# A change to a kernel

A Trainium2 kernel in raw Bass. Each change is traced through the code before it is run; then its result is given, and at the end why.

## The inputs

From the reference program:

~~~python
D_MODEL = 1024
BATCH = 1
SEQ = 512
DEPTH = 1
CHUNK = 64
Q_BLOCK = 128
FOX_HEADS = 8
FOX_HEAD_DIM = 64
FOX_WIDTH = FOX_HEADS * FOX_HEAD_DIM
DIFF_HEADS = 4
DIFF_HEAD_DIM = 64
DIFF_V_DIM = 2 * DIFF_HEAD_DIM
DIFF_WIDTH = DIFF_HEADS * DIFF_V_DIM
N_BRANCH = 2
IN_COLS = 3 * FOX_WIDTH + FOX_HEADS + 3 * DIFF_WIDTH + N_BRANCH * D_MODEL
N_GROUPS = 4
EXPERTS_PER_GROUP = 8
N_EXPERTS = N_GROUPS * EXPERTS_PER_GROUP
TOP_K_EXPERT = 2
D_EXPERT = D_MODEL // 2
MOE_BLOCK = 128
EPS = 1e-6
MIX_WIDTH = D_MODEL
NSA_WIDTH = MIX_WIDTH // 2
NSA_HEAD_DIM = 64
NSA_HEADS = NSA_WIDTH // NSA_HEAD_DIM
NSA_KV_HEADS = 2
NSA_GROUP = NSA_HEADS // NSA_KV_HEADS
NSA_KV_WIDTH = NSA_KV_HEADS * NSA_HEAD_DIM
CMP_STRIDE = 16
CMP_BLOCK = 2 * CMP_STRIDE
CMP_HIDDEN = 4 * NSA_HEAD_DIM
SEL_BLOCK = 64
N_SELECT = 16
WINDOW = 512
FORCED_SCORE = 1.0e4
MLSTM_WIDTH = MIX_WIDTH - NSA_WIDTH
MLSTM_HEADS = 4
MLSTM_V_DIM = MLSTM_WIDTH // MLSTM_HEADS
MLSTM_QK_DIM = MLSTM_V_DIM // 2
def setup_inputs(seed=0):
    out = dict(first_inputs(seed))
    for name, value in second_inputs(seed + 1).items():
        if name != "x":
            out[name + "_2"] = value
    return out
def setup_inputs(seed=0):
    import zlib
    import numpy as np
    out = dict(_drawn_inputs(seed))
    spreads = {}
    factors = {'lam_q1': 8.0,
     'g_subln': 2.99,
     'b_group': 6.534,
     'b_expert': 4.48,
     'g_final': 3.643,
     'cmp_pos_k_2': 64.0,
     'cmp_pos_v_2': 7.589,
     'conv_b_2': 6.98,
     'mlstm_norm_2': 3.799,
     'mix_norm_post_2': 3.595,
     'xattn_norm_pre_2': 4.37,
     'mem_norm_2': 2.757,
     'xattn_norm_post_2': 16.22,
     'ffn_norm_pre_2': 12.398,
     'ffn_norm_post_2': 24.637}
    for name, (base, spread) in spreads.items():
        noise = np.random.default_rng([zlib.crc32(name.encode()), seed]).standard_normal(out[name].shape)
        drawn = base * np.exp(spread * noise) if base else spread * noise
        out[name] = __import__('jax').numpy.asarray(drawn.astype(out[name].dtype))
    for name, factor in factors.items():
        out[name] = (out[name] * factor).astype(out[name].dtype)
    return out
~~~

## The kernel

This version passes the check below. Parts that the changes do not touch are left out, as marked.

~~~python
from contextlib import ExitStack
from itertools import chain
import numpy as np
import concourse.bass as bass
from concourse import mybir
F32 = mybir.dt.float32
FR = mybir.dt.float32r
U32 = mybir.dt.uint32
ALU = mybir.AluOpType
ACT = mybir.ActivationFunctionType
AX = mybir.AxisListType.X
NEG = -1.0e30
EPS = 1e-6
LAM_INIT = 0.8 - 0.6
CAP = 64
# ... lines 16 to 20 left out
PCOL = {}
# ... lines 22 to 26 left out
        PCOL[name] = (at, at + n)
        at += n
    return at
NPAR = param_layout()
CCOL = {"ident": (0, 128), "causal": (128, 256), "ones": (256, 384)}
NCON = 384
# ... lines 33 to 52 left out
            self.sems[name] = self.ctx.enter_context(self.nc.semaphore(name.replace(" ", "_")))
# ... lines 54 to 79 left out
    def ends(self, stage):
        return [("end", stage, e) for e in ("pe", "ve", "se", "ge") if ("end", stage, e) in self.table]
def build(nc, io):
    with ExitStack() as ctx:
        S = Signals(nc, ctx)
# ... lines 85 to 93 left out
        Sf, Sr = both("split", 8192)
        Hf, Hr = both("h", 8192)
        OT, OTr = both("ot", 4096)
        junk = sb("junk", 2048)
        con = sb("con", NCON)
        par = sb("par", NPAR)
# ... lines 100 to 118 left out
        def carve(at, n):
            assert at + n <= NA, (at, n)
            return arena[:, KC + at:KC + at + n]
# ... lines 122 to 124 left out
        def thirds(ap, k):
            return ap.rearrange("p (k n) -> p k n", k=k)
        ident, ones = C("ident"), C("ones")
        X3 = thirds(X[:, :], 4)
        Hh, Hl = thirds(Hr[:, 0:4096], 8), thirds(Hr[:, 4096:8192], 8)
        H2 = (Hh, Hl)
        OT3 = thirds(OT[:, :], 8)
        sw_hi, sw_lo = OTr[:, 3072:3360], OTr[:, 3360:3648]
        halves = [junk[:, 0:1024], junk[:, 1024:2048]]
        TQ = [tq[:, 0:512], tq[:, 512:1024]]
# ... lines 135 to 138 left out
        entries, pieces, jobs = [], [], {}
# ... lines 140 to 146 left out
        def dense(job, name, c0, n, kc=8, k0=0, mode="F", group=None):
# ... lines 148 to 159 left out
        for job, c0 in (("dq", 1544), ("dk", 2056), ("dv", 2568), ("fq", 0), ("fk", 512), ("fv", 1024)):
            dense(job, "w_in", c0, 512, group="g")
        for job, c0 in (("ga0", 3080), ("ga1", 3592), ("gb0", 4104), ("gb1", 4616)):
# ... lines 163 to 219 left out
        def piece(p):
            e, ks, cs, _, _ = pieces[p]
# ... lines 222 to 225 left out
        eps_t, zero_t = small(1), small(1)
# ... lines 227 to 231 left out
        dv = thirds(carve(4096, 2048), 4)
        T4 = thirds(carve(6144, 2048), 4)
        NB1 = [(carve(6144 + 1024 * i, 512), carve(6656 + 1024 * i, 512)) for i in range(2)]
        SR1 = [carve(8192 + 512 * i, 512) for i in range(4)]
# ... lines 236 to 241 stand in the diff
        fqT, fkT, fv = thirds(X[:, 0:2048], 4), thirds(X[:, 2048:4096], 4), thirds(OT[:, 0:2048], 4)
        dout = thirds(OT[:, 2048:4096], 4)
        gaT, gbT = thirds(carve(0, 4096), 8), thirds(carve(4096, 4096), 8)
# ... lines 245 to 268 left out
        NSA = [(p, i, br) for p in range(4) for i, br in [(None, 0)] + [(i, br) for i in range(4) for br in (1, 2)]]
# ... lines 270 to 272 left out
        norm_small = {n: (small(4), small(4)) for n in ("g_mix", "g_moe", "mix_pre", "mem", "x_pre", "ffn_pre")}
        post_small = {n: (small(8), small(4), small(4)) for n in ("mix_post", "x_post", "ffn_post")}
# ... lines 275 to 365 left out
        gpost = carve(0, 1024)
        ypost = thirds(carve(1024, 4096), 4)
        scr = [carve(o, 512) for o in (11264, 11776)]
        memt = thirds(carve(9216, 2048), 2)
        xk, xv, xq = thirds(carve(7168, 2048), 8), thirds(carve(9216, 2048), 2), thirds(carve(0, 4096), 8)
        spots = [carve(o, 512) for o in (4096, 4608, 5120, 5632, 6144, 6656, 11264, 11776)]
        SR4, PT4 = spots[0:5], spots[5:8]
# ... lines 373 to 380 stand in the diff
            pe_at, ve_at, se_at, ge_at, sp_at = (S.sees(e) for e in ("pe", "ve", "se", "ge", "sp"))
            where, holder, held, turn, pool = {}, [None] * 8, set(), {}, [RING]
# ... lines 383 to 398 left out
            def bank(*key):
                return PS[where[key]]
# ... lines 401 to 408 left out
            def vstep(ins, *events):
                own[0] += 1
                ins.then_inc(*ve_done("vector step", ("vstep", own[0]), *events))
                for w in ve_at(("vstep", own[0])):
                    ve.wait_ge(*w)
            def sstep(ins, *events):
                own[1] += 1
                ins.then_inc(*se_done("scalar step", ("sstep", own[1]), *events))
                for w in se_at(("sstep", own[1])):
                    se.wait_ge(*w)
# ... lines 419 to 428 left out
            def sp_load(e):
                view, src = entries[e]
                sp.dma_start(view(SLOT[place[e]]), src).then_inc(
                    *sp_done(f"weights in place {place[e]}", ("load", e), by=16))
# ... lines 433 to 442 left out
            def ve_lead_to(p):
                while led[0] <= p:
                    n = led[0]
                    led[0] += 1
                    e, ks, cs, last, _ = pieces[n]
                    hi, lo = piece(n)
                    for w in ve_at(("high", n)):
                        ve.wait_ge(*w)
                    ve.tensor_tensor(lo, loaded(e)[:, ks, cs], hi.bitcast(F32), ALU.subtract).then_inc(
                        *ve_done("weights low", ("low", n), *([("entry used", e)] if last else [])))
            def se_lead_to(p):
                while led[1] <= p:
                    n = led[1]
                    led[1] += 1
                    e, ks, cs, _, _ = pieces[n]
                    hi, lo = piece(n)
                    for w in se_at(("load", e), *([("piece used", n - 2)] if n > 1 else [])):
                        se.wait_ge(*w)
                    se.copy(hi, loaded(e)[:, ks, cs]).then_inc(*se_done("weights high", ("high", n)))
            def ve_lead(p):
                ve_lead_to(next_of_group(p))
            def se_lead(p):
                se_lead_to(next_of_group(p))
# ... lines 466 to 486 left out
            def beats_C(job, x, banks=None):
                for i, p in enumerate(jobs[job]):
                    hi, lo = piece(p)
                    for t in range(4):
# ... lines 491 to 496 left out
                        it.then_inc(*pe_done("products", ("prod", job, 4 * i + t),
# ... lines 498 to 522 left out
            def pe_F(job, x, kc, after=(), n=512, tick=no_tick):
                for w in pe_at(*after):
                    te.wait_ge(*w)
# ... lines 526 to 532 stand in the diff
                for i, p in enumerate(names):
                    hi, lo = piece(p)
                    if early is not None:
                        for w in pe_at(*early[i]):
                            te.wait_ge(*w)
                    for t in range(nt):
                        ps = take(job, t, hold=True) if i == 0 else bank(job, t)
                        for w in pe_at(("low", p)):
                            te.wait_ge(*w)
                        ts = slice(128 * t, 128 * t + 128)
                        for k in range(4):
                            it = mm3(ps[:, :], [a[:, 4 * i + k, ts] for a in x], (hi[:, k, :], lo[:, k, :]),
                                     i == k == 0, i == len(names) - 1 and k == 3)
                        used = [("piece used", p)] if t == nt - 1 else []
# ... lines 547 to 552 stand in the diff
                        tick()
                for t in range(nt):
                    tick()
            def walk_F(lead, job, cols, done, tick=no_tick):
# ... lines 557 to 561 left out
            def walk_T(lead, job, done, nt=4, tick=no_tick):
                for i, p in enumerate(jobs[job]):
                    lead(p)
                    if i == 0 and len(jobs[job]) > 1:
                        tick()
                for t in range(nt):
                    done(t)
                    tick()
            def ve_keep(job, dst_of, scale=None, every=2):
                def done(c):
                    if c % every == 0:
                        dst = dst_of(c)
                        for w in ve_at(("prod", job, c)):
                            ve.wait_ge(*w)
                        src = bank(job, c)[:, 0:dst.shape[-1]]
                        it = ve.tensor_copy(dst, src) if scale is None else \
                            ve.tensor_scalar(dst, src, scale, None, ALU.mult)
                        it.then_inc(*ve_done("vector copies", ("kept", job, c), ("free", job, c)))
                return done
            def se_keep(job, dst_of, scale=None):
                def done(c):
                    if c % 2:
                        dst = dst_of(c)
                        for w in se_at(("prod", job, c)):
                            se.wait_ge(*w)
                        src = bank(job, c)[:, 0:dst.shape[-1]]
# ... lines 588 to 592 left out
            def norm_tasks(nt):
                out = [("square", t) for t in range(nt)] + [("root", 0), ("norm", 0)]
                for t in range(nt):
                    out += ([("norm", t + 1)] if t + 1 < nt else []) + [("flip", t, 0), ("flip", t, 1)]
                return out
            def normed(nm, nt=4):
                return [("normlow", nm, t, half) for t in range(nt) for half in range(2)]
            def pe_norm(nm, what, t, half=0):
                if what == "flip":
                    ps = take("norm", nm, t, half)
                    for w in pe_at(("normed", nm, t)):
                        te.wait_ge(*w)
                    for k in range(4):
                        kk = 4 * half + k
                        it = te.transpose(ps[:, 128 * k:128 * k + 128], halves[t % 2][:, 128 * kk:128 * kk + 128],
                                          ident)
                    it.then_inc(*pe_done("tiles turned", ("turned", nm, t, half)))
            def se_norm(nm, src3, nt, dst, what, t, half=0):
                ssq, rstd = norm_small[nm]
                if what == "square":
                    if t > 1:
                        for w in se_at(("sq", nm, t - 2)):
                            se.wait_ge(*w)
                    se.activation(halves[t % 2], src3[:, t, :], ACT.Square, accum_out=ssq[:, t:t + 1]).then_inc(
                        *se_done("squares", ("sq", nm, t)))
                elif what == "root":
                    for w in se_at(("sq", nm, nt - 1), ("eps",)):
                        se.wait_ge(*w)
                    se.activation(rstd[:, 0:nt], ssq[:, 0:nt], ACT.Sqrt, bias=eps_t, scale=1.0 / 1024.0).then_inc(
                        *se_done("roots", ("root", nm)))
                elif what == "flip":
                    for w in se_at(("gained", nm, t, half)):
                        se.wait_ge(*w)
                    se.copy(dst[0][:, 4 * half:4 * half + 4, 128 * t:128 * t + 128], thirds(TQ[half], 4)).then_inc(
                        *se_done("tokens high", ("normhigh", nm, t, half)))
            def ve_norm(nm, src3, nt, dst, what, t, half=0, stored=None):
                ssq, rstd = norm_small[nm]
                if what == "root":
                    for w in ve_at(("root", nm)):
                        ve.wait_ge(*w)
                    vstep(ve.reciprocal(rstd[:, 0:nt], rstd[:, 0:nt]))
                elif what == "norm":
                    if t > 1:
                        for w in ve_at(("turned", nm, t - 2, 1), *([(stored, t - 2)] if stored else [])):
                            ve.wait_ge(*w)
# ... lines 638 to 657 stand in the diff
                    for w in ge_at(("normhigh", nm, t, 0)):
                        ge.wait_ge(*w)
                    ge.tensor_tensor(lo, thirds(TQ[0], 4), hi.bitcast(F32), ALU.subtract).then_inc(
                        *ge_done("tokens low by pool", ("normlow", nm, t, 0)))
            def se_small(src, n, name):
                se.copy(sw_hi[:, 0:n], src).then_inc(*se_done("small weights high", ("small high", name)))
            def ve_small(src, n, name):
                for w in ve_at(("small high", name)):
                    ve.wait_ge(*w)
                ve.tensor_tensor(sw_lo[:, 0:n], src, sw_hi[:, 0:n].bitcast(F32), ALU.subtract).then_inc(
                    *ve_done("small weights low", ("small", name)))
            def ve_softmax(key, scores, sc, cell, segs):
                for j, (o, w_, tab) in enumerate(segs):
                    vstep(ve.tensor_tensor_reduce(
                        out=sc[:, o:o + w_], in0=scores[:, o:o + w_], in1=tab, scale=1.0,
                        scalar=NEG if j == 0 else cell[:, j - 1:j], op0=ALU.add, op1=ALU.max,
                        accum_out=cell[:, j:j + 1]), *([("free",) + key] if j == len(segs) - 1 else []))
# ... lines 675 to 677 left out
            def se_softmax(key, sc, cell, n):
                for w in se_at(("max",) + key):
                    se.wait_ge(*w)
                se.activation(sc[:, 0:n], sc[:, 0:n], ACT.Exp, bias=cell[:, 3:4], accum_out=cell[:, 4:5]).then_inc(
                    *se_done("powers", ("exp",) + key))
            def pe_turn(key, sc, chunks):
# ... lines 684 to 688 left out
                it.then_inc(*pe_done("scores turned", ("turned",) + key))
# ... lines 690 to 735 left out
            def se_row(key, h, tab, freed):
                for w in se_at(("row", key, h), *freed):
                    se.wait_ge(*w)
                se.copy(tab[0], bank("row", key, h)[:, :]).then_inc(
# ... lines 740 to 745 left out
            def se_high(src, hi, key, c):
                se.copy(hi, src).then_inc(*se_done("tokens high", ("hi8", key, c)))
            def ve_low(src, hi, lo, key, c):
                for w in ve_at(("hi8", key, c)):
                    ve.wait_ge(*w)
                ve.tensor_tensor(lo, src, hi.bitcast(F32), ALU.subtract).then_inc(
                    *ve_done("tokens low", ("lo8", key, c)))
            def ge_low(src, hi, lo, key, c):
                for w in ge_at(("hi8", key, c)):
                    ge.wait_ge(*w)
                ge.tensor_tensor(lo, src, hi.bitcast(F32), ALU.subtract).then_inc(
# ... lines 757 to 763 left out
            def ge_split8(src3, hi, lo, key):
                for c in range(1, 8, 2):
                    ge_low(src3[:, c, :], hi[:, c, :], lo[:, c, :], key, c)
            def split8(key, part=slice(0, 8)):
                return [("lo8", key, c) for c in range(8)[part]]
            def sp_start():
# ... lines 770 to 820 stand in the diff
                    ps = take("forget")
                    for w in pe_at(("small", "ff")):
                        te.wait_ge(*w)
# ... lines 824 to 826 left out
                    it.then_inc(*pe_done("products", ("forget",)))
                elif what == "lambda":
# ... lines 829 to 831 left out
                    mm(ps[:, 0:2], con[0:64, 256:384], lp[0:64, :], True, True).then_inc(
# ... lines 833 to 1204 left out
                    src = bass.AP(io["par"].tensor, io["par"].offset + a + c, [[8 * NPAR, 16], [NPAR, 8]])
# ... lines 1206 to 1341 left out
                    *ge_done(f"{x_sem}rows in place {b % 2}", ("rows", b), by=16))
# ... lines 1343 to 1384 left out
                ve.tensor_tensor(HDT[b % 2][:, 0:m], HID[b % 2][:, 0:m], bank("up", b, 1)[:, 0:m], ALU.mult).then_inc(
                    *ve_done(f"{sig}hidden", ("hid", b), ("free", "up", b, 1)))
# ... lines 1387 to 1500 left out
                ve.tensor_copy(UP, bank("up", b, 1)[:, :]).then_inc(*ve_done("up rows", ("u", b), ("free", "up", b, 1)))
# ... lines 1502 to 1513 left out
                vstep(ve.tensor_reduce(hid_f, value, AX, ALU.add), ("free", "fold", b, 1))
# ... lines 1515 to 2353 left out
            def ve_ml():
# ... lines 2355 to 2357 left out
                for part, u in steps(16, 3, 4):
# ... lines 2359 to 2366 left out
                    if part == "B":
                        for w in ve_at(("ms", u), ("mw", u)):
                            ve.wait_ge(*w)
                        vstep(ve.tensor_tensor_reduce(out=sc[:, 0:n], in0=bank("ms", u)[:, 0:n], in1=sc[:, 0:n],
                                                      scale=0.125, scalar=0.0, op0=ALU.mult, op1=ALU.add,
                                                      accum_out=cell[:, 0:1]), ("free", "ms", u))
# ... lines 2373 to 2386 left out
            def sp_gain(nm, after):
                for w in sp_at(*after):
                    sp.wait_ge(*w)
                sp.dma_start(gpost, io[nm].partition_broadcast(128)).then_inc(
                    *sp_done("row gains", ("gain", nm), by=16))
            def pe_post(job, key, tick):
# ... lines 2393 to 2415 stand in the diff
                for w in ve_at(("psq", nm, 7)):
                    ve.wait_ge(*w)
                ve.tensor_tensor(ss, sq[:, 0:4], sq[:, 4:8], ALU.add).then_inc(*ve_done("square sums", ("psum", nm)))
                for w in ve_at(("proot", nm)):
                    ve.wait_ge(*w)
                vstep(ve.reciprocal(rs, rs))
            def se_begin(nm):
                _, ss, rs = post_small[nm]
                for w in se_at(("psum", nm)):
# ... lines 2425 to 2437 stand in the diff
            def pe_wout():
                tick = ticker(norm_tasks(2), lambda *task: pe_norm("mem", *task))
# ... lines 2440 to 2450 left out
            def se_wout():
                for w in se_at(*S.ends("ml")):
                    se.wait_ge(*w)
                for c in range(4, 8):
                    src, hi, _ = mix_part(c)
# ... lines 2456 to 2494 left out
            def ve_cross():
                def task(what, t, half=0):
                    if what == "begin":
# ... lines 2498 to 2504 stand in the diff
            def se_cross():
                def task(what, t, half=0):
                    if what == "begin":
# ... lines 2508 to 2553 left out
            def ve_xa():
# ... lines 2555 to 2557 left out
                for part, u in steps(16, 3, 4):
# ... lines 2559 to 2577 left out
                    elif part == "E" and i == 3:
                        for w in ve_at(("mixed", "xt", u, 0)):
                            ve.wait_ge(*w)
                        ve.tensor_copy(OT3[:, 2 * h, :], bank("xo", h, 0)[:, :]).then_inc(
                            *ve_done("vector copies", ("xout", h, 0), ("free", "xo", h, 0)))
                S.close("ve", "xa")
            def se_xa():
# ... lines 2585 to 2587 left out
                for part, u in steps(16, 3, 4):
# ... lines 2589 to 2595 left out
                    if part == "B":
                        for w in se_at(("max", "xs", u), *([("turned", "xt", u - 5)] if u > 4 else [])):
                            se.wait_ge(*w)
                        se.activation(SR4[u % 5][:, 0:256], bank("xs", u)[:, 0:256], ACT.Exp, bias=cell[:, 1:2],
                                      accum_out=cell[:, 2:3]).then_inc(
# ... lines 2601 to 2603 left out
                    elif part == "E" and i == 3:
                        for w in se_at(("mixed", "xt", u, 1)):
                            se.wait_ge(*w)
# ... lines 2607 to 2651 stand in the diff
            def ff_rows(c):
                return 4 if c < 5 else 2
            def split_a(c):
                return [a[:, 0:512 * ff_rows(c)].rearrange("p (k n) -> p k n", k=ff_rows(c)) for a in AS[c % 2]]
            def sp_ffn():
                for w in sp_at(*S.ends("ffn in")):
                    sp.wait_ge(*w)
                sp.dma_start(gffn, io["ffn_post"].partition_broadcast(128)).then_inc(
# ... lines 2660 to 2664 left out
                for t in range(4):
                    for w in sp_at(("xplus", "ffn_post", t)):
                        sp.wait_ge(*w)
                    sp.dma_start(io["out"][128 * t:128 * t + 128, :], X3[:, t, :]).then_inc(
# ... lines 2669 to 2672 left out
            def pe_ffn():
# ... lines 2674 to 2682 left out
                for c in range(6):
                    ah, al = split_a(c)
                    for m, p in enumerate(jobs[f"fd{c}"]):
# ... lines 2686 to 2688 left out
                        for t in range(4):
                            ts = slice(128 * t, 128 * t + 128)
                            for half in range(2):
                                hs = slice(512 * half, 512 * half + 512)
# ... lines 2693 to 2699 stand in the diff
                for c in range(6):
                    def times(m):
                        d = aT[:, 4 * c + m, :]
# ... lines 2703 to 2707 left out
                    walk_F(ve_lead, f"fu{c}", ff_cols(c), times)
                for c in range(6):
                    for p in jobs[f"fd{c}"]:
# ... lines 2711 to 2724 stand in the diff
                    def gate(m):
                        for w in se_at(("prod", f"fg{c}", m)):
                            se.wait_ge(*w)
# ... lines 2728 to 2751 stand in the diff
                    hi, lo = split_a(c)
                    for w in ge_at(("a high", c)):
                        ge.wait_ge(*w)
                    ge.tensor_tensor(lo, aT[:, 4 * c:4 * c + n, :], hi.bitcast(F32), ALU.subtract).then_inc(
# ... lines 2756 to 2843 left out
        S.table, S.live = S.fresh, True
# ... lines 2845 to 2857 left out
    con = np.zeros((128, NCON), np.float32)
# ... lines 2859 to 2869 left out
    sel = np.zeros((8, 8, 128), np.float32)
# ... lines 2871 to 2891 left out
    con, rcon, sel, db, bucket = constants()
# ... lines 2893 to 2898 left out
    par = np.concatenate([
        cols(g["g_mix"]), cols(g["b_gate"]), cols(g["g_subln"]), cols(g["g_moe"]), cols(g["mix_norm_pre_2"]),
        cols(g["xattn_norm_pre_2"]), cols(g["mem_norm_2"]), cols(g["ffn_norm_pre_2"]), cols(g["mlstm_norm_2"]),
        cols(g["conv_b_2"]), cw, cols(g["cmp_pos_k_2"]), cols(g["cmp_pos_v_2"]), rows(g["b_fgate"]), rows(gb2[0]),
        rows(gb2[1])], 1)
# ... lines 2904 to 2922 left out
def kernel(**inputs):
# ... lines 2924 to 2926 left out
    arrays, io = {}, {}
    for name, a in host_arrays(inputs).items():
        arrays[f"in_{name}"] = a
        io[name] = nc.dram_tensor(f"in_{name}", a.shape, mybir.dt.from_np(a.dtype), kind="ExternalInput").ap()
    io["out"] = nc.dram_tensor("out_0", (512, 1024), F32, kind="ExternalOutput").ap()
    io["hd"] = nc.dram_tensor("hd", (512, 1024), F32, kind="Internal").ap()
    io["yd"] = nc.dram_tensor("yd", (1024, 1024), F32, kind="Internal").ap()
    io["vd"] = nc.dram_tensor("vd", (8, 128, 1024), F32, kind="Internal").ap()
# ... lines 2935 to 2937 left out
~~~

## The check

Each version is built for the chip and then run in the instruction-level simulator with its race detector on. The run must end, and the outputs must be finite and agree with the reference within bounds. A version can fail by a data race, a semaphore race, a deadlock, NaN or inf, wrong values, a read of memory that it has not written, or a refusal by the build. The simulator fills memory that was never written with NaN and refuses most reads of bytes that still belong to an earlier tile.

## Change 1, to the kernel above

~~~diff
--- before.py
+++ after.py
@@ -236,6 +236,7 @@
         PT1 = [junk[:, 0:512], junk[:, 512:1024]]
         rows = carve(10240, 1024)
         sel = carve(11264, 1024)[0:8, :]
+        first_squares = carve(9216, 1024)
         frow, ftmp = rows[0:8, 0:512], rows[0:8, 512:1024]
         fz, zr = carve(8192, 1024)[0:8, 0:512], carve(8192, 1024)[0:8, 512:1024]
         diag = C("causal").rearrange("p (o n) -> p o n", o=1).broadcast_to([128, 4, 128])
@@ -373,8 +374,10 @@
         mem_m1, mem_m2 = (thirds(OTr[:, 2048 * i:2048 * i + 2048], 8) for i in range(2))
         aT = thirds(carve(0, 22 * 512), 22)
         gffn = carve(11264, 1024)
-        yffn = thirds(Sf[:, 0:4096], 4)
-        AS = [(Hr[:, 4096 * i:4096 * i + 2048], Hr[:, 4096 * i + 2048:4096 * i + 4096]) for i in range(2)]
+        last_buffer = (len(pieces) - 1) % 2
+        yffn = thirds(Sf[:, 4096 - 4096 * last_buffer:8192 - 4096 * last_buffer], 4)
+        AS = [(a[:, 0:2048], a[:, 2048:4096]) for a in (OTr, Hr)]
+        post_squares = carve(7168, 1024)
         def program(live):
             te, ve, se, ge, sp = (nc.tensor, nc.vector, nc.scalar, nc.gpsimd, nc.sync) if live else [Blank()] * 5
             pe_done, ve_done, se_done, ge_done, sp_done = (S.of(e) for e in ("pe", "ve", "se", "ge", "sp"))
@@ -526,7 +529,7 @@
                 for whole in beats_F(job, x, kc, n):
                     if whole:
                         tick()
-            def pe_T(job, x, after=(), nt=4, tick=no_tick, early=None):
+            def pe_T(job, x, after=(), nt=4, tick=no_tick, early=None, behind=None):
                 for w in pe_at(*after):
                     te.wait_ge(*w)
                 names = jobs[job]
@@ -547,6 +550,8 @@
                         if i == len(names) - 1:
                             it.then_inc(*pe_done("products", ("prod", job, t), *used))
                             give(job, t)
+                            if behind is not None:
+                                behind(t)
                         elif used:
                             it.then_inc(*pe_done("products", *used))
                     if i == 0 and len(names) > 1:
@@ -638,20 +643,51 @@
                     ve.tensor_scalar(halves[t % 2], src3[:, t, :], rstd[:, t:t + 1], None, ALU.mult).then_inc(
                         *ve_done("tiles scaled", ("normed", nm, t)))
                 elif what == "flip":
-                    a, _ = PCOL[nm]
-                    gain = par[:, a + 4 * half:a + 4 * half + 4].rearrange("p (k o) -> p k o", o=1)\
-                        .broadcast_to([128, 4, 128])
-                    for w in ve_at(("turned", nm, t, half), ("par",), *([("normlow", nm, t - 1, half)] if t else [])):
-                        ve.wait_ge(*w)
-                    ve.tensor_tensor(thirds(TQ[half], 4), thirds(bank("norm", nm, t, half)[:, :], 4), gain,
-                                     ALU.mult).then_inc(
-                        *ve_done("tiles gained", ("gained", nm, t, half), ("free", "norm", nm, t, half)))
+                    ve_gain(nm, t, half)
                     if half:
-                        hi, lo = (d[:, 4:8, 128 * t:128 * t + 128] for d in dst)
-                        for w in ve_at(("normhigh", nm, t, 1)):
-                            ve.wait_ge(*w)
-                        ve.tensor_tensor(lo, thirds(TQ[1], 4), hi.bitcast(F32), ALU.subtract).then_inc(
-                            *ve_done("tokens low", ("normlow", nm, t, 1)))
+                        ve_norm_low(nm, dst, t)
+            def ve_gain(nm, t, half):
+                a, _ = PCOL[nm]
+                gain = par[:, a + 4 * half:a + 4 * half + 4].rearrange("p (k o) -> p k o", o=1)\
+                    .broadcast_to([128, 4, 128])
+                for w in ve_at(("turned", nm, t, half), ("par",), *([("normlow", nm, t - 1, half)] if t else [])):
+                    ve.wait_ge(*w)
+                ve.tensor_tensor(thirds(TQ[half], 4), thirds(bank("norm", nm, t, half)[:, :], 4), gain,
+                                 ALU.mult).then_inc(
+                    *ve_done("tiles gained", ("gained", nm, t, half), ("free", "norm", nm, t, half)))
+            def ve_norm_low(nm, dst, t):
+                hi, lo = (d[:, 4:8, 128 * t:128 * t + 128] for d in dst)
+                for w in ve_at(("normhigh", nm, t, 1)):
+                    ve.wait_ge(*w)
+                ve.tensor_tensor(lo, thirds(TQ[1], 4), hi.bitcast(F32), ALU.subtract).then_inc(
+                    *ve_done("tokens low", ("normlow", nm, t, 1)))
+            def se_tile_root(nm, src, t, out):
+                ssq, rstd = norm_small[nm]
+                sstep(se.activation(out, src, ACT.Square, accum_out=ssq[:, t:t + 1]))
+                for w in se_at(("eps",)):
+                    se.wait_ge(*w)
+                se.activation(rstd[:, t:t + 1], ssq[:, t:t + 1], ACT.Sqrt, bias=eps_t, scale=1.0 / 1024.0).then_inc(
+                    *se_done("tile roots", ("tile root", nm, t)))
+            def ve_tile_recip(nm, t):
+                _, rstd = norm_small[nm]
+                for w in ve_at(("tile root", nm, t)):
+                    ve.wait_ge(*w)
+                vstep(ve.reciprocal(rstd[:, t:t + 1], rstd[:, t:t + 1]), ("tile recip", nm, t))
+            def se_tile_scale(nm, src, t):
+                _, rstd = norm_small[nm]
+                for w in se_at(("tile recip", nm, t), *([("turned", nm, t - 2, 1)] if t > 1 else [])):
+                    se.wait_ge(*w)
+                se.activation(halves[t % 2], src, ACT.Copy, scale=rstd[:, t:t + 1]).then_inc(
+                    *se_done("tiles scaled by scalar", ("normed", nm, t)))
+            def pe_flip(nm, t):
+                for half in range(2):
+                    pe_norm(nm, "flip", t, half)
+            def se_tile_high(nm, dst, t):
+                for half in range(2):
+                    se_norm(nm, None, 4, dst, "flip", t, half)
+            def ve_tile_gains(nm, t):
+                for half in range(2):
+                    ve_gain(nm, t, half)
             def ge_norm(nm, dst, what, t, half=0):
                 if what == "flip" and half == 0:
                     hi, lo = (d[:, 0:4, 128 * t:128 * t + 128] for d in dst)
@@ -770,51 +806,73 @@
                 for t in range(4):
                     sp.dma_start(X3[:, t, :], io["x"][128 * t:128 * t + 128, :]).then_inc(
                         *sp_done(f"x tile {t}", ("x", t), by=16))
-                sp.dma_start(con[:, :], io["con"]).then_inc(*sp_done("constants", ("con",), by=16))
-                sp.dma_start(par[:, :], io["par"]).then_inc(*sp_done("parameters", ("par",), by=16))
+                    if t == 0:
+                        sp.dma_start(con[:, :], io["con"]).then_inc(*sp_done("constants", ("con",), by=16))
+                        sp.dma_start(par[:, :], io["par"]).then_inc(*sp_done("parameters", ("par",), by=16))
+                sp_load(0)
                 sp.dma_start(wff, io["w_ff"]).then_inc(*sp_done("forget weights", ("wff",), by=16))
                 sp.dma_start(lamv[0:64, :], io["lam"]).then_inc(*sp_done("lambdas", ("lam",), by=16))
                 sp.dma_start(oh, io["bucket"]).then_inc(*sp_done("buckets", ("oh",), by=16))
                 sp.dma_start(rl, io["relT"]).then_inc(*sp_done("biases", ("rl",), by=16))
-                for e in range(3):
+                for e in (1, 2):
                     sp_load(e)
+                sp.dma_start(sel, io["sel"]).then_inc(*sp_done("selectors", ("sel",), by=16))
+                sp.dma_start(T4, io["dbias"].rearrange("p (h n) -> p h n", h=4)).then_inc(
+                    *sp_done("distance biases", ("T4",), by=16))
                 for w in sp_at(("vr", 0), ("vr", 1)):
                     sp.wait_ge(*w)
                 sp.dma_start(io["vd"], vr.rearrange("h (o n) -> h o n", o=1).broadcast_to([8, 128, 1024])).then_inc(
                     *sp_done("bias rows stored", ("vd",), by=16))
-                sp.dma_start(sel, io["sel"]).then_inc(*sp_done("selectors", ("sel",), by=16))
-                sp.dma_start(T4, io["dbias"].rearrange("p (h n) -> p h n", h=4)).then_inc(
-                    *sp_done("distance biases", ("T4",), by=16))
             def pe_start():
+                for w in pe_at(("con",)):
+                    te.wait_ge(*w)
+                for t in range(4):
+                    pe_flip("g_mix", t)
                 for half in range(2):
                     ps = take("vr", half)
                     for w in pe_at(("oh",), ("rl",)):
                         te.wait_ge(*w)
                     mm(ps[0:8, :], rl, oh[:, 512 * half:512 * half + 512], True, True).then_inc(
                         *pe_done("rows", ("vrow", half)))
-                for w in pe_at(("con",)):
-                    te.wait_ge(*w)
-                for task in norm_tasks(4):
-                    pe_norm("g_mix", *task)
             def ve_start():
                 ve.memset(eps_t, EPS).then_inc(*ve_done("vector step", ("eps",)))
                 ve.memset(zero_t, 0.0)
+                def scale(t):
+                    ve_tile_recip("g_mix", t)
+                    ve_norm("g_mix", X3, 4, H2, "norm", t)
+                scale(0)
+                scale(1)
+                for t in range(4):
+                    ve_tile_gains("g_mix", t)
+                    if 0 < t < 3:
+                        ve_tile_recip("g_mix", t + 1)
+                    ve_norm_low("g_mix", H2, t)
+                    if t == 2:
+                        ve_lead_to(0)
                 for half in range(2):
                     for w in ve_at(("vrow", half)):
                         ve.wait_ge(*w)
                     ve.tensor_copy(vr[:, 512 * half:512 * half + 512], bank("vr", half)[0:8, :]).then_inc(
                         *ve_done("vector copies", ("vr", half), ("free", "vr", half)))
-                for task in norm_tasks(4):
-                    ve_norm("g_mix", X3, 4, H2, *task)
             def se_start():
-                for task in norm_tasks(4):
-                    if task[0] == "square":
-                        for w in se_at(("x", task[1])):
-                            se.wait_ge(*w)
-                    se_norm("g_mix", X3, 4, H2, *task)
+                for w in se_at(("eps",)):
+                    se.wait_ge(*w)
+                sstep(se.activation(norm_small["g_mix"][1][:, 3:4], eps_t, ACT.Sqrt))
+                def root(t):
+                    for w in se_at(("x", t)):
+                        se.wait_ge(*w)
+                    se_tile_root("g_mix", X3[:, t, :], t, first_squares)
+                for t in range(4):
+                    root(t)
+                for t in range(4):
+                    se_tile_high("g_mix", H2, t)
+                    if 0 < t < 3:
+                        se_tile_scale("g_mix", X3[:, t + 1, :], t + 1)
+                    if t == 1:
+                        se_lead_to(0)
             def ge_start():
-                for task in norm_tasks(4):
-                    ge_norm("g_mix", H2, *task)
+                for t in range(4):
+                    ge_norm("g_mix", H2, "flip", t)
             EARLY = [("forget",), ("forget sum",), ("lambda",)]
             def pe_early(what):
                 if what == "forget":
@@ -2393,23 +2451,28 @@
                 early = [split8(key, slice(0, 4)), split8(key, slice(4, 8))]
                 for half in range(2):
                     pe_T(f"{job}{half}", H2, tick=tick, early=early if half == 0 else [(), ()])
+            def ve_rows_gain(job, nm, half, t):
+                c = slice(512 * half, 512 * half + 512)
+                for w in ve_at(("prod", f"{job}{half}", t), ("gain", nm)):
+                    ve.wait_ge(*w)
+                ve.tensor_tensor(ypost[:, t, c], bank(f"{job}{half}", t)[:, :], gpost[:, c], ALU.mult).then_inc(
+                    *ve_done("rows times gains", ("y", nm, half, t), ("free", f"{job}{half}", t)))
+            def se_rows_square(job, nm, half, t):
+                sq, _, _ = post_small[nm]
+                m = 4 * half + t
+                for w in se_at(("prod", f"{job}{half}", t), *([("psq", nm, m - 2)] if m > 1 else [])):
+                    se.wait_ge(*w)
+                se.activation(scr[t % 2], bank(f"{job}{half}", t)[:, :], ACT.Square, accum_out=sq[:, m:m + 1]).then_inc(
+                    *se_done("squares", ("psq", nm, m), ("free", f"{job}{half}", t)))
             def ve_post(job, nm, tick):
                 for half in range(2):
                     def keep(t):
-                        for w in ve_at(("prod", f"{job}{half}", t)):
-                            ve.wait_ge(*w)
-                        ve.tensor_copy(ypost[:, t, 512 * half:512 * half + 512], bank(f"{job}{half}", t)[:, :]).then_inc(
-                            *ve_done("vector copies", ("y", nm, half, t), ("free", f"{job}{half}", t)))
+                        ve_rows_gain(job, nm, half, t)
                     walk_T(ve_lead, f"{job}{half}", keep, tick=tick)
             def se_post(job, nm, tick):
-                sq, _, _ = post_small[nm]
                 for half in range(2):
                     def square(t):
-                        m = 4 * half + t
-                        for w in se_at(("y", nm, half, t), *([("psq", nm, m - 2)] if m > 1 else [])):
-                            se.wait_ge(*w)
-                        se.activation(scr[t % 2], ypost[:, t, 512 * half:512 * half + 512], ACT.Square,
-                                      accum_out=sq[:, m:m + 1]).then_inc(*se_done("squares", ("psq", nm, m)))
+                        se_rows_square(job, nm, half, t)
                     walk_T(se_lead, f"{job}{half}", square, tick=tick)
             def ve_begin(nm):
                 sq, ss, rs = post_small[nm]
@@ -2425,13 +2488,28 @@
                     se.wait_ge(*w)
                 se.activation(rs, ss, ACT.Sqrt, bias=eps_t, scale=1.0 / 1024.0).then_inc(
                     *se_done("roots", ("proot", nm)))
-            def ve_finish(nm, y, gain, t):
+            def ve_finish(nm, y, t):
                 _, _, rs = post_small[nm]
-                for w in ve_at(("gain", nm)):
-                    ve.wait_ge(*w)
-                vstep(ve.scalar_tensor_tensor(y[:, t, :], y[:, t, :], rs[:, t:t + 1], gain, ALU.mult, ALU.mult))
-                ve.tensor_tensor(X3[:, t, :], X3[:, t, :], y[:, t, :], ALU.add).then_inc(
+                ve.scalar_tensor_tensor(X3[:, t, :], y[:, t, :], rs[:, t:t + 1], X3[:, t, :], ALU.mult, ALU.add).then_inc(
                     *ve_done("x added", ("xplus", nm, t)))
+            def ve_tile_bias(nm, a, b):
+                sq, bias, _ = post_small[nm]
+                for w in ve_at(*[("psq", nm, t) for t in range(a, b)]):
+                    ve.wait_ge(*w)
+                ve.tensor_scalar(bias[:, a:b], sq[:, a:b], 1.0 / 1024.0, EPS, ALU.mult, ALU.add).then_inc(
+                    *ve_done("root biases", *[("pbias", nm, t) for t in range(a, b)]))
+            def se_post_root(nm, t):
+                sq, bias, rs = post_small[nm]
+                for w in se_at(("psq", nm, 4 + t), ("pbias", nm, t)):
+                    se.wait_ge(*w)
+                se.activation(rs[:, t:t + 1], sq[:, 4 + t:5 + t], ACT.Sqrt, bias=bias[:, t:t + 1],
+                              scale=1.0 / 1024.0).then_inc(*se_done("roots", ("proot", nm, t)))
+            def ve_tile_finish(nm, y, t):
+                _, _, rs = post_small[nm]
+                for w in ve_at(("proot", nm, t)):
+                    ve.wait_ge(*w)
+                vstep(ve.reciprocal(rs[:, t:t + 1], rs[:, t:t + 1]))
+                ve_finish(nm, y, t)
             def sp_wout():
                 sp_gain("mix_post", S.ends("ml"))
                 sp_used_jobs("wout0", "wout1")
@@ -2498,7 +2576,7 @@
                         ve_begin("mix_post")
                     else:
                         if what == "square":
-                            ve_finish("mix_post", ypost, gpost, t)
+                            ve_finish("mix_post", ypost, t)
                         ve_norm("x_pre", X3, 4, H2, what, t, half)
                 consume_cross(ve_lead, ve_keep, ticker(CROSS, task))
                 S.close("ve", "cross in")
@@ -2607,45 +2685,90 @@
                         se.copy(OT3[:, 2 * h + 1, :], bank("xo", h, 1)[:, :]).then_inc(
                             *se_done("scalar copies", ("xout", h, 1), ("free", "xo", h, 1)))
                 S.close("se", "xa")
-            FFN_IN = [("begin", 0)] + norm_tasks(4)
             def sp_xo():
                 sp_used_jobs("xq1")
                 sp_gain("x_post", S.ends("xa"))
                 sp_used_jobs("xo0", "xo1")
             def pe_xo():
                 pe_post("xo", "xo", no_tick)
-                for task in FFN_IN:
-                    pe_norm("ffn_pre", *task)
+                for t in range(4):
+                    pe_flip("ffn_pre", t)
                 S.close("pe", "ffn in")
             def ve_xo():
                 for w in ve_at(*S.ends("xa")):
                     ve.wait_ge(*w)
                 ve_split8(OT3, Hh, Hl, "xo")
-                ve_post("xo", "x_post", no_tick)
-                ve_begin("x_post")
-                for task in norm_tasks(4):
-                    if task[0] == "square":
-                        ve_finish("x_post", ypost, gpost, task[1])
-                    ve_norm("ffn_pre", X3, 4, H2, *task)
+                walk_T(ve_lead, "xo0", lambda t: ve_rows_gain("xo", "x_post", 0, t))
+                ve_tile_bias("x_post", 0, 4)
+                for p in jobs["xo1"]:
+                    ve_lead(p)
+                ve_lead_to(jobs["fg0"][0])
+                def gain(t):
+                    ve_rows_gain("xo", "x_post", 1, t)
+                def finish(t):
+                    ve_tile_finish("x_post", ypost, t)
+                gain(0)
+                gain(1)
+                finish(0)
+                gain(2)
+                finish(1)
+                ve_tile_recip("ffn_pre", 0)
+                gain(3)
+                finish(2)
+                ve_tile_recip("ffn_pre", 1)
+                ve_tile_gains("ffn_pre", 0)
+                finish(3)
+                ve_norm_low("ffn_pre", H2, 0)
+                ve_tile_recip("ffn_pre", 2)
+                ve_tile_gains("ffn_pre", 1)
+                ve_tile_recip("ffn_pre", 3)
+                ve_norm_low("ffn_pre", H2, 1)
+                for t in (2, 3):
+                    ve_tile_gains("ffn_pre", t)
+                    ve_norm_low("ffn_pre", H2, t)
                 S.close("ve", "ffn in")
             def se_xo():
                 for w in se_at(*S.ends("xa")):
                     se.wait_ge(*w)
                 se_split8(OT3, Hh, "xo")
-                se_post("xo", "x_post", no_tick)
-                se_begin("x_post")
-                for task in norm_tasks(4):
-                    for w in se_at(*([("xplus", "x_post", task[1])] if task[0] == "square" else
-                                     [("prod", "xo1", 3)] if task[0] == "flip" else [])):
+                walk_T(se_lead, "xo0", lambda t: se_rows_square("xo", "x_post", 0, t))
+                for p in jobs["xo1"]:
+                    se_lead(p)
+                se_lead_to(jobs["fg0"][0])
+                def root(t):
+                    se_rows_square("xo", "x_post", 1, t)
+                    se_post_root("x_post", t)
+                def root2(t):
+                    for w in se_at(("xplus", "x_post", t)):
                         se.wait_ge(*w)
-                    se_norm("ffn_pre", X3, 4, H2, *task)
+                    se_tile_root("ffn_pre", X3[:, t, :], t, post_squares)
+                def scale(t):
+                    se_tile_scale("ffn_pre", X3[:, t, :], t)
+                root(0)
+                root(1)
+                root2(0)
+                root(2)
+                root2(1)
+                scale(0)
+                root(3)
+                root2(2)
+                scale(1)
+                for w in se_at(("prod", "xo1", 3)):
+                    se.wait_ge(*w)
+                se_tile_high("ffn_pre", H2, 0)
+                root2(3)
+                scale(2)
+                se_tile_high("ffn_pre", H2, 1)
+                scale(3)
+                se_tile_high("ffn_pre", H2, 2)
+                se_tile_high("ffn_pre", H2, 3)
                 S.close("se", "ffn in")
             def ge_xo():
                 for w in ge_at(*S.ends("xa")):
                     ge.wait_ge(*w)
                 ge_split8(OT3, Hh, Hl, "xo")
-                for task in norm_tasks(4):
-                    ge_norm("ffn_pre", H2, *task)
+                for t in range(4):
+                    ge_norm("ffn_pre", H2, "flip", t)
                 S.close("ge", "ffn in")
             def ff_cols(c):
                 return 512 if c < 5 else 256
@@ -2693,7 +2816,10 @@
                                 for k in range(2):
                                     it = mm3(bank("ffn", t, half)[:, :], (ah[:, 2 * m + k, ts], al[:, 2 * m + k, ts]),
                                              (wh[:, k, hs], wl[:, k, hs]), c == m == k == 0, c == 5 and k == 1)
-                        it.then_inc(*pe_done("products", ("piece used", p), ("a used", c), ("ffn", c)))
+                                if c == 5:
+                                    it.then_inc(*pe_done("products", ("ffn", t, half)))
+                        if c < 5:
+                            it.then_inc(*pe_done("products", ("piece used", p), ("a used", c)))
             def ve_ffn():
                 for w in ve_at(*S.ends("ffn in")):
                     ve.wait_ge(*w)
@@ -2711,14 +2837,23 @@
                         ve_lead(p)
                 for t in range(4):
                     for half in range(2):
-                        for w in ve_at(("ffn", 5)):
+                        hs = slice(512 * half, 512 * half + 512)
+                        for w in ve_at(("ffn", t, half), ("gain", "ffn_post")):
                             ve.wait_ge(*w)
-                        ve.tensor_copy(yffn[:, t, 512 * half:512 * half + 512], bank("ffn", t, half)[:, :]).then_inc(
-                            *ve_done("vector copies", ("y", "ffn_post", t, half)))
-                ve_begin("ffn_post")
-                for t in range(4):
-                    ve_finish("ffn_post", yffn, gffn, t)
+                        ve.tensor_tensor(yffn[:, t, hs], bank("ffn", t, half)[:, :], gffn[:, hs], ALU.mult).then_inc(
+                            *ve_done("rows times gains", ("y", "ffn_post", t, half)))
+                        if half == 0:
+                            ve_tile_bias("ffn_post", t, t + 1)
+                    if t:
+                        ve_tile_finish("ffn_post", yffn, t - 1)
+                ve_tile_finish("ffn_post", yffn, 3)
             def se_ffn():
+                def high(c):
+                    n = ff_rows(c)
+                    for w in se_at(*(S.ends("up") if c else []), *[("a", c, m) for m in range(n)],
+                                   *([("a used", c - 2)] if c > 1 else [])):
+                        se.wait_ge(*w)
+                    se.copy(split_a(c)[0], aT[:, 4 * c:4 * c + n, :]).then_inc(*se_done("tokens high", ("a high", c)))
                 for w in se_at(*S.ends("ffn in")):
                     se.wait_ge(*w)
                 for c in range(6):
@@ -2728,24 +2863,23 @@
                         se.activation(aT[:, 4 * c + m, :], bank(f"fg{c}", m)[:, :], ACT.Silu).then_inc(
                             *se_done("gates", ("silu", c, m), ("free", f"fg{c}", m)))
                     walk_F(se_lead, f"fg{c}", ff_cols(c), gate)
+                    if c == 5:
+                        high(0)
                     walk_F(se_lead, f"fu{c}", ff_cols(c), lambda m: None)
                 for c in range(6):
-                    n = ff_rows(c)
-                    for w in se_at(*S.ends("up"), *[("a", c, m) for m in range(n)],
-                                   *([("a used", c - 2)] if c > 1 else [])):
-                        se.wait_ge(*w)
-                    se.copy(split_a(c)[0], aT[:, 4 * c:4 * c + n, :]).then_inc(*se_done("tokens high", ("a high", c)))
+                    if c:
+                        high(c)
                     for p in jobs[f"fd{c}"]:
                         se_lead(p)
                 sq, _, _ = post_small["ffn_post"]
-                for m in range(8):
-                    t, half = m // 2, m % 2
-                    for w in se_at(("y", "ffn_post", t, half), *([("psq", "ffn_post", m - 2)] if m > 1 else [])):
-                        se.wait_ge(*w)
-                    se.activation(halves[half][:, 0:512], yffn[:, t, 512 * half:512 * half + 512], ACT.Square,
-                                  accum_out=sq[:, 4 * half + t:4 * half + t + 1]).then_inc(
-                        *se_done("squares", ("psq", "ffn_post", m)))
-                se_begin("ffn_post")
+                for t in range(4):
+                    for half in range(2):
+                        m = 4 * half + t
+                        for w in se_at(("ffn", t, half), *([("psq", "ffn_post", m - 1)] if t else [])):
+                            se.wait_ge(*w)
+                        se.activation(halves[half][:, 0:512], bank("ffn", t, half)[:, :], ACT.Square,
+                                      accum_out=sq[:, m:m + 1]).then_inc(*se_done("squares", ("psq", "ffn_post", m)))
+                    se_post_root("ffn_post", t)
             def ge_ffn():
                 for c in range(6):
                     n = ff_rows(c)
~~~

### Trace

1. Hunks in order.
 - `first_squares` = arena 9216 to 10240.
 - `yffn` is now given as the split half opposite the last piece. `AS` becomes `(OTr, Hr)`. `post_squares` = arena 7168 to 8192.
 - `pe_T` gains `behind`, default None.
 - The norm code is split into per-tile helpers: events "tile root" and "tile recip", and a scalar `ACT.Copy` scaling.
 - `sp_start` reorders its loads; the pe, ve, se and ge start routines become per tile.
 - The post path multiplies gains straight from PSUM, and squares read PSUM too. `ve_finish` becomes one instruction. Per-tile roots use `bias`.
 - The xo stage is hand-scheduled.
 - The FFN gets per-bank `("ffn", t, half)` events, an early `high(0)`, and per-tile endings.

2. Start, first trips. SE waits `("eps",)`, writes `rstd[:, 3:4]` with `sstep`, and later rewrites that column at t=3 itself. `root` waits `("x", t)`; `se_tile_root` then squares into `first_squares` with an `sstep` wait, then runs Sqrt from `ssq[:, t:t+1]`. The accumulator is therefore complete before it is read, and the next square into the same scratch follows that wait. VE takes "tile root", reciprocates under `vstep`, and scales tiles 0 and 1 into `halves[0]` and `halves[1]`. VE reads X3 only after SE, which waited for the load.

3. Start, middle and last trips. SE order: high 0, high 1, scale 2, piece high 0, high 2, scale 3, high 3. VE order: gains 0, low 0, gains 1, recip 2, low 1, gains 2, recip 3, low 2, `ve_lead_to(0)`, gains 3, low 3. Scale 2 needs recip 2, which follows gains 1. Gains 1 needs turned 1, made from VE's own scale 1. Scale 3 needs recip 3, behind gains 2, which needs scale 2. `ve_lead_to(0)` needs SE's piece 0, issued before high 2. There is no cycle. Overwriting `halves[t % 2]` is closed by `("turned", nm, t - 2, 1)`.

4. Does TQ get overwritten early? `ve_gain` waits `("normlow", nm, t - 1, half)`. Half 0 comes from Pool and half 1 from VE, and each follows its `normhigh`. It does not.

5. PE now takes eight flip banks before the two "vr" banks. The vr takes need gained tiles, which VE supplies before it waits for `("vrow", half)`. SP blocks on vr only after loads 0 to 2, so VE's piece 0 is available.

6. `sel` and `T4` now load before the vr waits, so `oh` and `rl` may still be unread. Their places are in left-out lines. `vr` was likely already disjoint from both, since the old loads did not wait for its store. Whether `oh`, `rl` or `vr` touch 6144 to 8192, 9216 to 10240 or 11264 upward cannot be settled from the printed lines.

7. Post path arithmetic. Formerly y was raw, squares were of raw y, and finish computed y·rs·gain. Now y is raw·gain, squares are of raw PSUM, and finish is y·rs + X3: the same value. Gains are waited for by `("gain", nm)` in `ve_rows_gain`. SP issues the mix gain before `sp_used_jobs("wout0", "wout1")` and the x gain before the xo jobs, so no loop forms. The VE read of PSUM has one PSUM tensor, with the gain in SBUF, which is legal.

8. VE and SE now both read bank `(job, t)` after the same "prod" event, unordered. The Trainium skill's PSUM page says such read-read pairs on one bank and quadrant raise a collision on silicon. A detector keyed on conflicting accesses with a write would not report it. What this one counts is not printed, so this stays a risk.

9. Both engines also publish `("free", f"{job}{half}", t)`. If `Signals` kept only one, a later take could miss a reader. Its lines are left out. In xo the flips wait for "normed", which follows the root chain. Tile 0's chain begins after both engines finish xo0, but it does not by itself cover every xo1 bank. This second risk stays open.

10. Root biases. `post_small` is (8, 4, 4). `bias[:, a:b]` = sq/1024 + EPS, and Sqrt takes sq[4+t]/1024 plus that bias, which is the full mean. `se_post_root` waits `psq` 4+t and `pbias` t. For m=4 the scratch wait is psq 2, also `scr[0]`; m=7 waits psq 5, `scr[1]`.

11. xo order by hand. VE: gain 0, gain 1, finish 0, gain 2, finish 1, recip 0, gain 3, finish 2, recip 1, gains 0, finish 3, low 0, recip 2, gains 1, recip 3, low 1, then tiles 2 and 3. SE: root 0, root 1, root2 0, root 2, root2 1, scale 0, root 3, root2 2, scale 1, high 0, root2 3, scale 2, high 1, scale 3, high 2, high 3. Finish 2 needs root 2, issued before scale 0. Gains 0 needs scale 0, which needs recip 0, earlier on VE. Low 0 needs high 0. Recip 3 needs root2 3, whose xplus 3 precedes low 0. High 1 needs gains 1, whose waits are turned 1 and low 0. Each wait points to something already reachable, so there is no deadlock.

12. Leading fg0's first piece early: its high waits for piece n-2, used inside xo1's first part, which PE reaches without VE or SE doing any xo1 gain. Overwriting H2 by high 0 is held by `("prod", "xo1", 3)`. Lows follow highs.

13. `post_squares` lies in old xk space and is written after xa ends. aT writes there follow the "ffn in" ends.

14. FFN buffers. `high(0)` writes OTr 0 to 2048 while H2 is still read from Hr: disjoint. OT was last read by the xo split. c=1 writes Hr and keeps `S.ends("up")`. Pool's low follows "a high". c=2 waits "a used" 0.

15. FFN end. fd5 covers two rows, so it has one piece with k=0,1; `("ffn", t, half)` fires once per bank after the stop. yffn sits in the next-to-last piece's half. PE's matmuls complete in order, so that piece is fully read before `("ffn", 0, 0)`. The dropped last "piece used" has no n-2 waiter. SE's `m - 1` wait is t-1 of the same half, guarding `halves[half]`. VE's bias t needs SE's square of half 0 only; finish t-1 then needs a root SE can issue. The last trip, finish 3, has the same form.

16. `ACT.Copy` with a per-partition scale fits func(scale·in + bias). The output and input are SBUF.

17. Weighing: no certain fault appears. The riskiest new access is the paired VE and SE read of each product bank with its double "free". For the data, both readers are closed against the producer by `("prod", f"{job}{half}", t)`. The reuse side rests on left-out lines, as do the moved `sel` and `T4` loads. The forecast is a pass, with a data race as the main alternative.

Verdict before the run: it passes the check (chance of passing: 73 in 100).

### Result

The version failed with a data race.

~~~text
PsumBankConflict: PSUM bank conflict (core 0): DVE READ(ps7) and the earlier Activation READ(ps7) both use PSUM bank 7, partitions 0-31, and nothing orders them: the earlier instruction is Activation instruction #762 and engine DVE is only synchronized with Activation instructions through #761.
Prior Instruction I-16177 : ACT Activation wait:S[products]>=123 out=[dt.float32@arenaf_set+15360:[[16448, 128], [1, 512]], dt.float32@sm_set+59:[[128, 128], [1, 1]]] in=[dt.float32@ps7_set:[[512, 128], [1, 512]], 0, 1, 0] func=ActivationFunctionType.Square  update:S[squares]++1
Current Instruction I-13888 : DVE TensorTensor wait:S[row_gains]>=16 out=[dt.float32@arenaf_set+5120:[[16448, 128], [1, 512]]] in=[dt.float32@ps7_set:[[512, 128], [1, 512]], dt.float32@arenaf_set+4096:[[16448, 128], [1, 512]]] op=AluOpType.mult  update:S[rows_times_gains]++1
~~~

## Trying a fix

Step 8 found it: `ve_rows_gain` (waiting row_gains>=16) and Activation #762 (products>=123) both read ps7, and DVE is synchronized with Activation only through #761. Each square needs to wait for `"y"`, in the FFN too; that also orders `ve_finish`, and SE's `"free"` then covers both readers.

~~~diff
--- before.py
+++ after.py
@@ -2457,9 +2457,9 @@
                     ve.wait_ge(*w)
                 ve.tensor_tensor(ypost[:, t, c], bank(f"{job}{half}", t)[:, :], gpost[:, c], ALU.mult).then_inc(
-                    *ve_done("rows times gains", ("y", nm, half, t), ("free", f"{job}{half}", t)))
+                    *ve_done("rows times gains", ("y", nm, half, t)))
             def se_rows_square(job, nm, half, t):
                 sq, _, _ = post_small[nm]
                 m = 4 * half + t
-                for w in se_at(("prod", f"{job}{half}", t), *([("psq", nm, m - 2)] if m > 1 else [])):
+                for w in se_at(("y", nm, half, t), *([("psq", nm, m - 2)] if m > 1 else [])):
                     se.wait_ge(*w)
                 se.activation(scr[t % 2], bank(f"{job}{half}", t)[:, :], ACT.Square, accum_out=sq[:, m:m + 1]).then_inc(
@@ -2876,5 +2876,5 @@
                     for half in range(2):
                         m = 4 * half + t
-                        for w in se_at(("ffn", t, half), *([("psq", "ffn_post", m - 1)] if t else [])):
+                        for w in se_at(("y", "ffn_post", t, half), *([("psq", "ffn_post", m - 1)] if t else [])):
                             se.wait_ge(*w)
                         se.activation(halves[half][:, 0:512], bank("ffn", t, half)[:, :], ACT.Square,
~~~

Each bank is now read by VE, then by SE, then freed once. In xo every gain precedes the root that waits for it, and gain 3 follows only recip 0, whose root2 0 comes before root 3 on SE, so no cycle forms. The FFN order has the same form. The remaining risk is a later fault that the early stop hid, in the hand-ordered xo stage, the moved buffers or the left-out slot logic. A pass is more likely than not. Chance of passing: 77 in 100.

The patched version passed the check.

The pass confirms the read order in the post path. The message names only a pair from `ve_rows_gain` and `se_rows_square`, so no run shows the FFN hunk's need alone, and the patched version was not run on a chip. It cures the fault, giving up the overlap of both reads of one bank. "Each bank is … freed once" is false of FFN banks: they publish no `"free"`. "Gain 3 follows only recip 0" is also false: finish 1 precedes it, and its root 1 is issued before root2 0.

## Why change 1 failed

The message and the Trainium skill's PSUM page give the rule: two engines on one bank and quadrant need an order, even when both only read. Before the change, ScalarE squared `ypost` in SBUF, and only VectorE read the bank.

On a chip, overlapping reads do harm: the page measures a ScalarE read with a VectorE read raising `PSUM_COLLISION` on 20 of 20 executes, with mostly wrong data. This kernel was not run on a chip.

The trace in hindsight. Step 8 found the exact pair and cited the page, then discounted it: "A detector keyed on conflicting accesses with a write would not report it". That is true of such a detector, but nothing showed that this check is one. The check counts PSUM bank conflicts among data races, and the page includes reads against reads.

Step 17's "no certain fault appears" is false. Its closure against the producer, `("prod", f"{job}{half}", t)`, does hold, but that wait orders each reader after PE and says nothing between the two readers.

Step 15 checked the FFN ending for deadlock and buffers but missed the same pair on `bank("ffn", t, half)`. There `("ffn", t, half)` was the only wait of either engine that concerned the bank; the gain and earlier-square waits did not order the two reads.

Step 9's doubt concerned the two `("free", ...)` publications. In the patched version ScalarE alone publishes that event, after a square that waits for VectorE's read. The missing order could be seen in the waits of the diff, without any left-out line.

To carry over. When a change makes two engines access the same PSUM bank in the same 32-partition quadrant, look for waits that order one access after the other, in either direction. A shared wait on the matmul does not order two later readers against each other, and two reads conflict as well.
